# A change to a kernel

A Trainium2 kernel in raw Bass. Each change is traced through the code before it is run; then its result is given, and at the end why.

## The inputs

From the reference program:

~~~python
D_MODEL = 1024
BATCH = 1
SEQ = 1024
DEPTH = 2
DEC_BATCH = 8
DEC_SEQ = 16
PAST_LEN = 256
CHUNK = 64
QBLOCK = 128
N_GROUPS = 4
GROUP_W = D_MODEL // N_GROUPS
MIX_W = N_GROUPS * GROUP_W
EPS = 1e-6
MLA_H = 4
MLA_DN = 64
MLA_DR = 32
MLA_DV = GROUP_W // MLA_H
MLA_R = 128
ROPE_THETA = 10000.0
DIFF_H = 4
DIFF_DH = GROUP_W // (2 * DIFF_H)
SGU_H = 4
SGU_CHUNK = 128
SGU_DC = GROUP_W // SGU_H
GDN_H = 4
GDN_DK = GROUP_W // GDN_H
GDN_DV = GROUP_W // GDN_H
GDN_CONV = 4
GDN_CHUNK = 64
D_FF = 2816
FFN_CONV = 3
T5_BUCKETS = 32
T5_MAX_DIST = 128
IN_COLS = (MLA_H * (MLA_DN + MLA_DR), MLA_R, MLA_DR,
           2 * DIFF_H * DIFF_DH, 2 * DIFF_H * DIFF_DH, 2 * DIFF_H * DIFF_DH,
           GROUP_W, GROUP_W,
           3 * GROUP_W, GROUP_W, GDN_H, GDN_H)
D_IN = sum(IN_COLS)
kernel_name = 'hybrid_streaming_encoder_step'
~~~

The reference program's inputs, by name, type and shape:

~~~text
x_prompt: float32 [1, 1024, 1024]
x_sample: float32 [8, 16, 1024]
cache_mla_latent: float32 [2, 8, 256, 128]
cache_mla_krope: float32 [2, 8, 256, 32]
cache_diff_k: float32 [2, 8, 256, 4, 2, 32]
cache_diff_v: float32 [2, 8, 256, 4, 64]
state_gdn_conv: float32 [2, 8, 3, 768]
state_gdn_s: float32 [2, 8, 4, 64, 64]
state_ffn_conv: float32 [2, 8, 2, 5632]
t5_table: float32 [32, 4]
final_g: float32 [1024]
norm1_g: float32 [2, 1024]
w_in: float32 [2, 1024, 2856]
mla_lat_g: float32 [2, 128]
mla_w_uk: float32 [2, 128, 4, 64]
mla_w_uv: float32 [2, 128, 4, 64]
diff_lam_q1: float32 [2, 32]
diff_lam_k1: float32 [2, 32]
diff_lam_q2: float32 [2, 32]
diff_lam_k2: float32 [2, 32]
diff_sub_g: float32 [2, 64]
sgu_ln_g: float32 [2, 256]
sgu_ln_b: float32 [2, 256]
sgu_w: float32 [2, 4, 128, 128]
sgu_b: float32 [2, 4, 128]
gdn_conv_w: float32 [2, 4, 768]
gdn_a_log: float32 [2, 4]
gdn_dt_bias: float32 [2, 4]
gdn_norm_g: float32 [2, 64]
w_out: float32 [2, 1024, 1024]
norm2_g: float32 [2, 1024]
ffn_w_up: float32 [2, 1024, 5632]
ffn_conv_w: float32 [2, 3, 5632]
ffn_w_down: float32 [2, 2816, 1024]
~~~

## The kernel

This version passes the check below. Parts that the changes do not touch are left out, as marked.

~~~python
from contextlib import ExitStack, contextmanager
import concourse.bass as bass
from concourse import mybir
F32 = mybir.dt.float32
F32R = mybir.dt.float32r
ALU = mybir.AluOpType
ACT = mybir.ActivationFunctionType
AX_X = mybir.AxisListType.X
P = 128
DEPTH = 2
D_MODEL, SEQ, DEC_BATCH, DEC_SEQ, PAST = 1024, 1024, 8, 16, 256
SAMPLE = DEC_BATCH * DEC_SEQ
TOK = SEQ + SAMPLE
KD = D_MODEL // P
TT = TOK // P
PT_TILES = SEQ // P
NB, BLK = 3, TOK // 3
HEADS, HD = 4, 64
MLA_DN, MLA_DR, MLA_R = 64, 32, 128
D_FF = 2816
FF_TILES = D_FF // P
# ... lines 22 to 52 left out
class Link:
    def __init__(self, eng, sem):
        self.eng, self.sem, self.n = eng, sem, 0
    def __call__(self, ins):
        self.n += 1
        ins.then_inc(self.sem, 1)
        self.eng.wait_ge(self.sem, self.n)
WSLOTS, SSLOTS, SLOT = 2, 3, 1056
EARLY = 3
DQK_W, DV_AT, GDN_W, SV_AT, SU_AT, MLA_W, OUT_W, FFN_W = 0, 4, 6, 16, 18, 20, 24, 32
# ... lines 63 to 68 left out
    parts = FF_TILES // 2
    tiles, ups = [], 0
# ... lines 71 to 80 left out
def build(nc, d):
    top = ExitStack()
    with top:
        slab = 212736 // 4
        top.enter_context(nc.sbuf_tensor("slab", [P, slab], F32))
        base = nc.sbuf_base - 4 * slab
        used = {}
        def at(name, shape, byte, dtype=F32):
            used[name] = used.get(name, 0) + 1
            size = 4
            for n in shape[1:]:
                size *= n
            byte = int(byte)
            assert byte % 32 == 0 and byte + size <= 4 * slab, (name, byte, size)
            return nc.alloc_sbuf_tensor_at(name if used[name] == 1 else f"{name}_{used[name]}", shape, dtype,
                                           offset=base + byte)
        def R(rows, more=0):
            return 49152 + int(rows * ROW) // 32 * 32 + more
        par = at("par", [P, PCOLS], 0)
        ones = at("ones", [P, P], 1280)
        ab = at("gdn_ab", [P, TT, 8], 1792)
        gd = at("gdn_g", [P, TT, HEADS], 2080)
        beta = at("gdn_beta", [P, TT, HEADS], 2240)
# ... lines 104 to 106 left out
        ws = at("w_split", [P, SSLOTS, 2, SLOT], 15360 + WSLOTS * SLOT * 4, F32R)
# ... lines 108 to 112 left out
        qT = at("qT", [97, HEADS, TOK], R(30))
# ... lines 114 to 117 left out
        dv = at("dv", [P, TT, 256], R(4))
# ... lines 119 to 121 left out
        o_mla = at("o_mla", [P, 2, TOK], R(14))
        o_diff = at("o_diff", [P, 2, TOK], R(16))
# ... lines 124 to 134 left out
        o_sgu = at("o_sgu", [P, 2, TOK], R(10))
# ... lines 136 to 144 left out
        kq_keep = nc.dram_tensor("kq_keep", (2, P, PT_TILES, 2, 4, P), F32, kind="Internal").ap()
        k_stack = at("k_stack", [P, 4, SEQ], R(24, 21248), F32R)
        q_stack = at("q_stack", [P, 2, 4, P], R(2), F32R)
# ... lines 148 to 156 stand in the diff
            lo, hi = PC[name]
            return par[:, lo + a:(hi if b is None else lo + b)]
        def busy_product(pe, out, w=256):
            pe.matmul(out[:, 0:w], C("ident"), cst[:, CC["upto"][0]:CC["upto"][0] + w], start=True, stop=True)
        def clear(sems):
# ... lines 162 to 170 left out
        def stage(*names):
            with ExitStack() as st:
                sems = [st.enter_context(nc.semaphore(n)) for n in names]
                with nc.Block() as block:
                    yield block, sems
                clear(sems)
# ... lines 177 to 198 left out
        def w_load(sp, l, n):
            if n >= W_TILES:
                return
            if n >= WSLOTS:
                sp.wait_ge(w_lod, n - WSLOTS + 1)
            src, w = w_source(l, n)
            sp.dma_start(wf[:, n % WSLOTS, 0:w], src).then_inc(w_loaded[n % WSLOTS], 16)
# ... lines 206 to 252 left out
        def bank(n, b, r=P):
            return PS[0:r, (n * NB + b) % 6, 0:BLK]
        def sgu_stage(l):
# ... lines 256 to 261 left out
            tmp4 = at("gate_tmp", [P, 4, TT, HEADS], R(26, 10528))
            own = lambda n: "A"
            with stage("sgu_par", "prod_ready", "freed_a", "sv_ready", "sv_freed", "vn_ready", "mix_ready", "mix_done",
                       "sgu_out", "sgu_link", "w_masked", "var_recip", "var_root", "sp_arg", "sp_exp", "qn_in") as (block, sems):
                spar, ready, fa, svr, svf, vnr, mr, md, so, lnk, wm, vrc, vrt, sarg, sexp, qnin = sems
                @block.sync
                def _(sp):
                    sp.dma_start(wsT[:, :, :, :], d["sgu_wT"][l]).then_inc(spar, 16)
                    sp.dma_start(ln[:, :, :], d["sgu_ln"][l]).then_inc(spar, 16)
# ... lines 271 to 282 stand in the diff
                    products(pe, SU_AT, SGU_TILES, ready, {"A": fa}, own)
                    pe.wait_ge(wm, 1)
                    pe.wait_ge(fa, SGU_TILES * NB)
# ... lines 286 to 296 left out
                def _(pool):
                    for n in range(SU_AT, MLA_W + 2):
                        w_low(pool, n)
                @block.scalar
                def _(act):
                    w_high(act, SU_AT)
                    act.wait_ge(svr, TT)
                    w_high(act, SU_AT + 1)
# ... lines 305 to 322 stand in the diff
                    dve.wait_ge(spar, 48)
                    for e, mask in enumerate(("upto", "tri16")):
                        link(dve.tensor_tensor(wsT[:, e], wsT[:, e], C(mask).unsqueeze(1).to_broadcast([P, HEADS, P]),
# ... lines 326 to 338 left out
                    dve.scalar_tensor_tensor(out=tmp4[:, 0], in0=ab[:, :, 0:4], scalar=-1.0, in1=ab[:, :, 0:4],
                                             op0=ALU.mult, op1=ALU.min).then_inc(sarg, 1)
                    dve.wait_ge(vrt, 1)
                    for t in range(TT):
                        link(dve.tensor_scalar(sv[:, t, :], sv[:, t, :], bn[:, t, 6:7], bn[:, t, 7:8],
# ... lines 344 to 349 stand in the diff
                        dve.wait_ge(mr, t + 1)
                        tt = tmp[:, t % 2, :].rearrange("p (a q) -> p a q", a=2)
                        dve.tensor_tensor(tt, PS[:, t % 2, 0:256].rearrange("p (a q) -> p a q", a=2),
# ... lines 353 to 373 stand in the diff
                (aux, ready, fa, fv, lsq, lsum, lready, krready, lnk, kvout, lrc, lrt) = sems
                freed = {"A": fa, "V": fv}
# ... lines 376 to 400 left out
                def _(pe):
                    for n in range(MLA_LATE):
# ... lines 403 to 417 left out
                        if n == QR:
                            lat_sums(pe, range(2, NB))
                @block.gpsimd
# ... lines 421 to 426 stand in the diff
                        if n >= 1:
                            act.wait_ge(ready, NB * n)
# ... lines 429 to 442 left out
                def _(dve):
# ... lines 444 to 465 left out
                    for b in range(NB):
                        dve.wait_ge(ready, QR * NB + b + 1)
# ... lines 468 to 483 stand in the diff
                dst = kq_keep[n % 2, 32 * g:32 * g + 32, :, n // 2, :, :].rearrange("r i s c -> s r i c")
                for s in range(4):
                    src = halves[32 * s:32 * s + 32, e, 0:SEQ].bitcast(F32).rearrange("r (i c) -> r i c", c=P)
# ... lines 487 to 498 left out
        def diff_stage(l, bias_p):
# ... lines 500 to 504 left out
            with stage("prod_ready", "freed_a", "dv_ready", "dv_freed", "lam_link", "lam_exp", "lam_dot", "bias_in",
# ... lines 506 to 512 left out
                def low(eng, b, k):
                    j = b * KD + k
                    cols = slice(b * BLK, (b + 1) * BLK)
                    eng.wait_ge(hh, j + 1)
                    return eng.tensor_tensor(h2[:, 1, k, cols], full[:, j % (2 * KD), :], h2[:, 0, k, cols].bitcast(F32),
                                             ALU.subtract)
                @block.sync
                def _(sp):
# ... lines 521 to 531 left out
                    for n in range(DIFF_TILES):
                        w_load(sp, l, DQK_W + n + 4)
                        sp.wait_ge(split, n + 1)
                        keep_stacked(sp, n, halves[:, n % 2], kept[n % 2])
# ... lines 536 to 545 stand in the diff
                def _(pe):
# ... lines 547 to 607 left out
                def _(dve):
# ... lines 609 to 641 left out
                    for n in range(DIFF_TILES):
# ... lines 643 to 645 left out
                        for b in range(NB):
# ... lines 647 to 650 left out
                            ins = dve.tensor_tensor(halves[:, n % 2, 1, cols], src[:, cols],
# ... lines 652 to 656 left out
                    for t in range(TT):
# ... lines 658 to 664 stand in the diff
                        for c in range(2):
                            pe.matmul(PS[:, 2 * pr + c, :], wuk[:, pr * P:(pr + 1) * P],
                                      latT[:, 512 * c:512 * c + 512], start=True, stop=True).then_inc(wready, 1)
# ... lines 668 to 674 stand in the diff
                def _(act):
                    for pr in range(2):
                        for c in range(2):
                            act.wait_ge(wready, 2 * pr + c + 1)
                            for e in range(2):
                                act.copy(kT[0:64, 2 * pr + e, 512 * c:512 * c + 512],
# ... lines 681 to 689 stand in the diff
                @block.gpsimd
                def _(pool):
                    for hh in range(HEADS):
# ... lines 693 to 700 stand in the diff
        def latent_attention(block, sems, kT, val, Pb, PTb, stat, tail_done):
            s_ready, max_done, p_done, r_ready, w_ready, pt_ready, pt_done, av_done, o_done = sems
# ... lines 703 to 707 left out
            def tiles(p, c):
                return range(4 * c, min(4 * c + 4, pairs[p][0] + 1))
            def S(e):
# ... lines 711 to 818 left out
        class GdnStart:
            SEMS = ("zeroed", "s0_in", "decay_ready")
            LAG = 3
            MASKS = ("ident", "tri64", "neg64", "tri16", "neg16")
            def __init__(self):
                self.dc = at("decay_col", [P, TT, 8], R(22, 2048))
                self.vn = at("v_new", [P, 256], R(22, 39680))
                self.S = at("S", [P, 2, 2, 64], R(22, 40704))
# ... lines 827 to 832 stand in the diff
                pool.memset(self.Sb[:, :, :, :], 0.0).then_inc(self.zeroed, 1)
# ... lines 834 to 847 left out
            def columns(self, dve, link):
                for e, name in enumerate(self.MASKS):
# ... lines 850 to 873 stand in the diff
                    start.take(more)
                def part(ap, b):
                    return ap[:, b * BLK:(b + 1) * BLK]
# ... lines 877 to 879 left out
                def _(sp):
                    for b in range(NB):
                        sp.dma_start(spread[group(b), :], d["consts8"][0:rows, lo:lo + tiles * P]).then_inc(spread_in, 16)
                    if load is not None:
# ... lines 884 to 899 stand in the diff
                        start.decays(pe)
                    pe.wait_ge(eps_ready, 1)
# ... lines 902 to 905 left out
                    for i, n in enumerate(taken):
                        if i < tiles - 1:
                            pe.wait_ge(sq_act, i + 1)
                        else:
# ... lines 910 to 916 stand in the diff
                    for u in range(tiles * NB):
# ... lines 918 to 923 left out
                def _(dve):
                    link = Link(dve, lnk)
                    ins = dve.memset(eps_t[:, :, :], div * eps)
                    if sums_of is not None:
                        link(ins)
                        dve.memset(eps_t[:, PT_TILES, 0:HEADS], div * SUB_EPS)
                        e = eps_t[:, 0:PT_TILES, 0:HEADS]
                        link(dve.tensor_tensor(e, sums_of[:, :, :], sums_of[:, :, :], ALU.mult))
# ... lines 932 to 938 stand in the diff
                        prepare(dve, link)
                    for i, n in enumerate(taken):
                        if parts[n][2] is not None:
                            dve.wait_ge(sq_act, i + 1)
# ... lines 943 to 945 left out
                    for u in range(tiles * NB):
                        n, b = divmod(u, NB)
                        src, scale, _ = parts[n]
# ... lines 949 to 958 left out
        def diff_gdn_stage(l, bias):
# ... lines 960 to 968 left out
            new = at("conv_new", [P, 6, (DEC_BATCH + 1) * pad], R(7, 2112))
# ... lines 970 to 976 left out
# ... lines 977 to 984 stand in the diff
# ... lines 985 to 991 left out
            def weave(attention, projection):
# ... lines 993 to 1000 left out
# ... lines 1001 to 1007 stand in the diff
# ... lines 1008 to 1018 left out
                    def projection():
                        for t in range(ITEMS):
# ... lines 1021 to 1028 left out
                            if j == 0 and 0 <= n < 6:
                                sp.wait_ge(cdone, n + 1)
                                sp.dma_start(y_keep[:, n, LEFT:SEQ], acc[:, LEFT:SEQ]).then_inc(acc_kept, 16)
                                sp.dma_start(y_keep[:, n, SM].rearrange("p (b j) -> p b j", b=DEC_BATCH),
                                             sample_view(acc, GDN_TAPS, 0, DEC_SEQ)).then_inc(acc_kept, 16)
                            n, j = divmod(t - 28, TILE_ITEMS)
                            if j == 0 and 6 <= n < JOIN_TILES:
                                sp.wait_ge(fa, (n + 1) * NB)
# ... lines 1037 to 1056 stand in the diff
                        yield True
# ... lines 1058 to 1309 left out
        def gdn_mix_stage(l, begun):
            order = [0, 2, 1, 3]
# ... lines 1312 to 1318 stand in the diff
            LTn = at("decay_gap_strict", [P, HEADS, 64], R(22, 3648))
# ... lines 1320 to 1326 left out
            W = at("NT_and_T", [P, 3, HEADS, P], R(22, 20032))
# ... lines 1328 to 1339 left out
            with stage(*names) as (block, sems):
# ... lines 1341 to 1349 left out
                def tile_of(k):
                    return PT_TILES if k == 0 else k - 1
# ... lines 1352 to 1355 left out
                def states_before(k):
                    return 0 if k == 0 else ROUNDS + 2 * (k - 1)
# ... lines 1358 to 1375 left out
                def _(sp):
                    sp.wait_ge(st_done, ROUNDS)
# ... lines 1378 to 1387 stand in the diff
                    def masked(e):
                        return near[:, e, :].unsqueeze(1).to_broadcast([P, HEADS, 64])
                    for k in range(TT):
# ... lines 1391 to 1396 left out
                        if k == 1:
                            pool.wait_ge(kb_ready, 1)
                            for b in range(DEC_BATCH):
                                ins = pool.tensor_scalar(ktm[:, b, :], kt[:, 0, :], C("batch_of_row")[:, b:b + 1],
# ... lines 1401 to 1404 left out
                        pool.tensor_tensor(powers(1)[:, :, 64:128], NT0[:, :, :], masked(IDENT),
                                           ALU.add).then_inc(t1_done, 1)
                @block.tensor
                def _(pe):
                    def prep(k, i):
# ... lines 1410 to 1417 stand in the diff
                                for ch in halves:
                                    pe.matmul(PS[ch, 3, o * 64:(o + 1) * 64], gb[:, o, :], tri[:, ch],
# ... lines 1420 to 1624 left out
                def _(dve):
# ... lines 1626 to 1631 left out
                        return ap.rearrange("p (r n) i -> p r (n i)", r=2)
# ... lines 1633 to 1646 stand in the diff
                        cols = slice(t * P, (t + 1) * P)
                        step = 64 if t < PT_TILES else 16
                        if i == 0:
                            dve.wait_ge(er_done, k + 1)
                            for o in range(HEADS):
                                hh = order[o]
                                ins = dve.tensor_scalar(LT[:, o, :], PS[:, 3, o * 64:(o + 1) * 64], dc[:, t, hh:hh + 1],
# ... lines 1654 to 1736 left out
                            add_round(2 * (i - 3) + 1)
# ... lines 1738 to 1761 stand in the diff
                        if u >= 6:
# ... lines 1763 to 1789 stand in the diff
                        w_high(act, OUT_W + n + 2)
                        if n >= 1:
                            for b in range(NB):
# ... lines 1793 to 1797 left out
                                else:
                                    if i >= 2:
                                        act.wait_ge(sqa, i - 1)
                                    act.activation(sq[i % 2][:, :], x[:, n - 1, cols], ACT.Square).then_inc(sqr, 1)
# ... lines 1802 to 1809 stand in the diff
                            for b in range(NB):
                                i = NB * (n - 2) + b
                                pool.wait_ge(sqr, i + 1)
                                pool.wait_ge(sqa, i)
                                pool.tensor_tensor(ss[:, b, :], ss[:, b, :], sq[i % 2][:, :], ALU.add).then_inc(sqa, 1)
# ... lines 1815 to 1822 stand in the diff
                        xs = x[:, n, cols]
                        dve.tensor_tensor(xs, xs, bank(n, b), ALU.add).then_inc(added, 1)
# ... lines 1825 to 1829 left out
        def ffn_stages(l):
            pad = FFN_TAPS - 1
            W, _ = conv_rows(FFN_TAPS)
# ... lines 1833 to 2124 left out
                def _(sp):
                    sp.dma_start(y[:, :, :], y_keep).then_inc(y_moved, 16)
                    sp.wait_ge(y_moved, 16)
# ... lines 2128 to 2347 left out
                def _(sp):
                    for i in range(2 * NB):
                        b, half = divmod(i, 2)
                        ks = slice(KD // 2 * half, KD // 2 * (half + 1))
                        cols = slice(b * BLK, (b + 1) * BLK)
                        sp.wait_ge(rows, KD // 2 * (i + 1))
                        sp.dma_start(d["o_y"][:, ks, cols], yT[:, ks, cols]).then_inc(yo, 16)
                    sp.wait_ge(yo, 32 * NB)
                @block.tensor
                def _(pe):
                    pe.matmul(PS[:, 7, 0:BLK], ones[:, :], ss[:, NB - 1, :], start=True, stop=True).then_inc(smr, 1)
                @block.scalar
                def _(act):
                    act.wait_ge(rcd, 1)
                    act.sqrt(ss[:, NB - 1, :], PS[:, 7, 0:BLK]).then_inc(rtd, 1)
# ... lines 2363 to 2429 left out
                def _(pe):
                    pe.wait_ge(t5_in, 32)
                    pe.matmul(PS[0:HEADS, 0, :], t5[:, :], hot[:, :], start=True, stop=True).then_inc(hot_ready, 1)
                    for b in range(NB - 1):
                        pe.wait_ge(ssr, b + 1)
                        pe.matmul(PS[:, 4 + b, 0:BLK], ones[:, :], ss[:, b, :], start=True, stop=True).then_inc(smr, 1)
                    pe.wait_ge(const_in, 16)
                    pe.wait_ge(t5_read, 16 * 20)
                    for c in range(2):
                        pe.matmul(PS[:, 1 + c, :], C("flip"), fl[:, 512 * c:512 * c + 512], start=True, stop=True)
                    pe.matmul(PS[:, 3, 0:272], C("flip16"), fl[:, 1024:1296], start=True, stop=True).then_inc(flip_ready, 1)
                @block.scalar
                def _(act):
                    for b in range(NB):
                        act.wait_ge(x_in[b], 16)
                        if b >= 2:
                            act.wait_ge(sqd, b - 1)
                        act.activation(sq[:, b % 2], x[:, :, b * BLK:(b + 1) * BLK], ACT.Square).then_inc(sqr, 1)
                    for b in range(NB - 1):
                        act.wait_ge(rcd, b + 1)
                        act.sqrt(ss[:, b, :], PS[:, 4 + b, 0:BLK])
# ... lines 2451 to 2478 left out
        with nc.Fori(0, DEPTH) as l:
# ... lines 2480 to 2513 left out
                def _(pool):
                    pool.memset(own_v[:, :, :], 0.0).then_inc(own_blank, 1)
                    pool.tensor_copy(cache_lT[:, :, PAST:KEYS], latT[:, SM].rearrange("p (b j) -> p b j", b=DEC_BATCH)
                                     ).then_inc(tail_done, 1)
                    pool.wait_ge(tail_done, 1)
                    pool.wait_ge(kept_out, 32)
                    pool.tensor_copy(cache_kr[64:96, :, PAST:KEYS],
                                     krT[64:96, SM].rearrange("p (b j) -> p b j", b=DEC_BATCH)).then_inc(tail_done, 1)
                    pool.wait_ge(tail_done, 2)
                    pool.memset(own_lat[:, :, :], 0.0).then_inc(own_blank, 1)
                latent_attention(block, sems, kT, val, Pb, PTb, stat, tail_done)
            samples_stage(l, lat_s)
            begun = GdnStart()
            head_norm_stage([(y[:, n, :], HD ** -0.5 if n < 2 else 1.0, None) for n in range(4)], 1.0, EPS,
                            start=begun)
# ... lines 2529 to 2534 stand in the diff
                            + [(y[:, n, :], G("gdn_g"), gate_b[:, n, :]) for n in range(2)], HD, EPS, sums_of=s_col,
                            prepare=lambda dve, link: link(dve.tensor_tensor(G("sub_g"), G("sub_g"),
                                                                             G("one_minus_lam"), ALU.mult)),
# ... lines 2538 to 2557 left out
    cols = [q[..., 0:64].reshape(DEPTH, D_MODEL, 256), q[..., 64:96].reshape(DEPTH, D_MODEL, P),
            swapped(q[..., 64:96]).reshape(DEPTH, D_MODEL, P), w[:, :, 384:512], kr, swapped(kr), zero,
            w[:, :, 544:800], w[:, :, 800:1056], w[:, :, 1312:1568], w[:, :, 1824:2592], w[:, :, 2592:2848]]
# ... lines 2561 to 2649 left out
    inv = (np.float32(10000.0) ** (-np.arange(0, 32, 2, dtype=np.float32) / np.float32(32))).astype(np.float32)
# ... lines 2651 to 2685 left out
    return tuple(c(t) for t in (
        yT[None, 0:SEQ], yT[SEQ:].reshape(DEC_BATCH, DEC_SEQ, D_MODEL), lat_p, kr_p, dk_p, dv_p, gc_p, gs_p, fc_p,
        lat_s, kr_s, dk_s, dv_s, gc_s, gs_s, fc_s, sv))
# ... lines 2689 to 2697 left out
~~~

## The check

Each version is built for the chip and then run in the instruction-level simulator with its race detector on. The run must end, and the outputs must be finite and agree with the reference within bounds. A version can fail by a data race, a semaphore race, a deadlock, NaN or inf, wrong values, a read of memory that it has not written, or a refusal by the build. The simulator fills memory that was never written with NaN and refuses most reads of bytes that still belong to an earlier tile.

## Change 1, to the kernel above

~~~diff
--- before.py
+++ after.py
@@ -148,9 +148,11 @@
         kq_row = at("kq_row", [P, 2, 4, P], R(3))
         s_col = at("s_col", [P, PT_TILES, HEADS], R(35, 2176))
         PS = top.enter_context(nc.psum_tensor("PS", [P, 8, 512], F32))
-        keep_names = ("w_in0", "w_in1", "w_hi", "w_lo", "x_moved", "kept_out", "out_done", "y_moved", "split_kept0", "split_kept1", "states_out")
+        keep_names = ("w_in0", "w_in1", "w_hi", "w_lo", "x_moved", "kept_out", "out_done", "y_moved", "split_kept0", "split_kept1", "states_out",
+                      "row_kept0", "row_kept1")
         lsem = [top.enter_context(nc.semaphore(n)) for n in keep_names]
-        w_loaded, (w_hid, w_lod, x_moved, kept_out, out_done, y_moved, kept0, kept1, states_out) = lsem[0:2], lsem[2:]
+        w_loaded, (w_hid, w_lod, x_moved, kept_out, out_done, y_moved, kept0, kept1, states_out,
+                   *row_kept) = lsem[0:2], lsem[2:]
         def C(name):
             return cst[:, CC[name][0]:CC[name][1]]
         def G(name, a=0, b=None):
@@ -271,12 +273,15 @@
                     sp.dma_start(sb[:, :, :, :], d["sgu_b"][l]).then_inc(spar, 16)
                     for n in range(SV_AT + 4, MLA_W + 4):
                         w_load(sp, l, n)
+                    sp.wait_ge(row_kept[0], 32)
+                    sp.wait_ge(row_kept[1], 32)
                     for hh in range(HEADS):
                         sp.dma_start(qT[0:64, hh, :], qn_keep[64 * (hh % 2):64 * (hh % 2) + 64, hh // 2, :]).then_inc(qnin, 16)
                     sp.wait_ge(vnr, TT)
                     sp.dma_start(d["o_sv"][l], sv[:, TT - 1, :]).then_inc(so, 16)
                     sp.wait_ge(so, 16)
                     sp.wait_ge(qnin, 16 * HEADS)
+                    sp.wait_ge(out_done, 48)
                 @block.tensor
                 def _(pe):
                     token_products(pe, SV_AT, 264, svr, svf)
@@ -305,18 +310,18 @@
                     w_high(act, MLA_W)
                     act.wait_ge(vrc, 1)
                     act.sqrt(bn[:, :, 7], bn[:, :, 7]).then_inc(vrt, 1)
+                    act.wait_ge(sarg, 1)
+                    act.activation(tmp4[:, 1], tmp4[:, 0], ACT.Exp)
+                    act.activation(tmp4[:, 2], ab[:, :, 4:8], ACT.Exp, scale=-1.0)
+                    act.activation(tmp4[:, 3, 0, :], G("a_log"), ACT.Exp).then_inc(sexp, 1)
+                    act.wait_ge(sexp, 1)
+                    act.activation(tmp4[:, 1], tmp4[:, 1], ACT.Ln, bias=1.0).then_inc(sexp, 1)
                     for n in range(SGU_TILES):
                         for b in range(NB):
                             act.wait_ge(ready, n * NB + b + 1)
                             act.copy(suT[:, n, b * BLK:(b + 1) * BLK], bank(n, b)).then_inc(fa, 1)
                         if n == 0:
                             w_high(act, MLA_W + 1)
-                    act.wait_ge(sarg, 1)
-                    act.activation(tmp4[:, 1], tmp4[:, 0], ACT.Exp)
-                    act.activation(tmp4[:, 2], ab[:, :, 4:8], ACT.Exp, scale=-1.0)
-                    act.activation(tmp4[:, 3, 0, :], G("a_log"), ACT.Exp).then_inc(sexp, 1)
-                    act.wait_ge(sexp, 1)
-                    act.activation(tmp4[:, 1], tmp4[:, 1], ACT.Ln, bias=1.0).then_inc(sexp, 1)
                 @block.vector
                 def _(dve):
                     link = Link(dve, lnk)
@@ -344,6 +349,14 @@
                                                ALU.subtract, ALU.mult))
                         link(dve.tensor_tensor(sv[:, t, :], sv[:, t, :], ln[:, 0, :], ALU.mult))
                         dve.tensor_tensor(sv[:, t, :], sv[:, t, :], ln[:, 1, :], ALU.add).then_inc(vnr, 1)
+                    dve.wait_ge(sexp, 2)
+                    link(dve.scalar_tensor_tensor(out=tmp4[:, 1], in0=ab[:, :, 0:4], scalar=0.0, in1=tmp4[:, 1],
+                                                  op0=ALU.max, op1=ALU.add))
+                    link(dve.scalar_tensor_tensor(out=gd[:, :, :], in0=tmp4[:, 1], scalar=-1.0,
+                                                  in1=tmp4[:, 3, 0, :].unsqueeze(1).to_broadcast([P, TT, HEADS]),
+                                                  op0=ALU.mult, op1=ALU.mult))
+                    link(dve.tensor_scalar(tmp4[:, 2], tmp4[:, 2], 1.0, None, ALU.add))
+                    dve.reciprocal(beta[:, :, :], tmp4[:, 2])
                     dve.wait_ge(fa, SGU_TILES * NB)
                     for t in range(TT):
                         cols = slice(t * P, (t + 1) * P)
@@ -353,21 +366,21 @@
                                           sb[:, int(t == TT - 1)], ALU.add).then_inc(md, 1)
                         dve.wait_ge(md, t + 1)
                         dve.tensor_tensor(suT[:, :, cols], tt, suT[:, :, cols], ALU.mult)
-                    dve.wait_ge(sexp, 2)
-                    link(dve.scalar_tensor_tensor(out=tmp4[:, 1], in0=ab[:, :, 0:4], scalar=0.0, in1=tmp4[:, 1],
-                                                  op0=ALU.max, op1=ALU.add))
-                    link(dve.scalar_tensor_tensor(out=gd[:, :, :], in0=tmp4[:, 1], scalar=-1.0,
-                                                  in1=tmp4[:, 3, 0, :].unsqueeze(1).to_broadcast([P, TT, HEADS]),
-                                                  op0=ALU.mult, op1=ALU.mult))
-                    link(dve.tensor_scalar(tmp4[:, 2], tmp4[:, 2], 1.0, None, ALU.add))
-                    dve.reciprocal(beta[:, :, :], tmp4[:, 2])
+        cosT = at("cosT", [P, TOK], R(24))
+        sinT = at("sinT", [P, TOK], R(25))
+        t1 = at("rope_t1", [P, NB, BLK], R(26))
+        LAT, KR, QR, QS = 0, 1, 2, 3
+        def turn_queries(dve, link, b):
+            cols = slice(b * BLK, (b + 1) * BLK)
+            link(dve.scalar_tensor_tensor(out=bank(QS, b), in0=bank(QS, b), scalar=(MLA_DN + MLA_DR) ** -0.5,
+                                          in1=sinT[:, cols], op0=ALU.mult, op1=ALU.mult))
+            for hh in range(HEADS):
+                ins = dve.tensor_tensor(qT[64:96, hh, cols], t1[32 * hh:32 * hh + 32, b, :],
+                                        bank(QS, b)[32 * hh:32 * hh + 32], ALU.add)
+            return ins
         def mla_stage(l):
-            cosT = at("cosT", [P, TOK], R(24))
-            sinT = at("sinT", [P, TOK], R(25))
-            t1 = at("rope_t1", [P, NB, BLK], R(26))
             sq = at("lat_sq", [P, NB, BLK], R(27))
             tk = at("rope_tk", [64, BLK], R(35))
-            LAT, KR, QR, QS = 0, 1, 2, 3
             own = lambda n: "V" if n in (KR, QR, QS) else "A"
             with stage("mla_aux", "prod_ready", "freed_a", "freed_v", "lat_sq_ready", "lat_sum", "lat_ready", "kr_ready",
                        "mla_link", "kv_out", "lat_recip", "lat_root") as (block, sems):
@@ -421,6 +434,11 @@
                 def _(pool):
                     for n in range(MLA_W + 2, OUT_W + 2):
                         w_low(pool, n)
+                    pool.wait_ge(w_lod, OUT_W + 2)
+                    for half in range(2):
+                        cols = slice(64 * half, 64 * half + 64)
+                        pool.memset(qT[96:97, :, 0:SEQ].rearrange("p h (i c) -> p h i c", c=P)[:, :, :, cols],
+                                    1.0 - half)
                 @block.scalar
                 def _(act):
                     def split(n):
@@ -468,16 +486,9 @@
                         dve.scalar_tensor_tensor(out=t1[:, b, :], in0=bank(QR, b), scalar=scale,
                                                  in1=cosT[:, b * BLK:(b + 1) * BLK], op0=ALU.mult,
                                                  op1=ALU.mult).then_inc(fv, 1)
-                    for b in range(NB):
+                    for b in range(NB - 1):
                         dve.wait_ge(ready, QS * NB + b + 1)
-                        link(dve.scalar_tensor_tensor(out=bank(QS, b), in0=bank(QS, b), scalar=scale,
-                                                      in1=sinT[:, b * BLK:(b + 1) * BLK], op0=ALU.mult,
-                                                      op1=ALU.mult))
-                        for hh in range(HEADS):
-                            ins = dve.tensor_tensor(qT[64:96, hh, b * BLK:(b + 1) * BLK],
-                                                    t1[32 * hh:32 * hh + 32, b, :],
-                                                    bank(QS, b)[32 * hh:32 * hh + 32], ALU.add)
-                        ins.then_inc(fv, 1)
+                        turn_queries(dve, link, b).then_inc(fv, 1)
         def keep_stacked(sp, n, halves, done):
             for g in range(4):
                 e = g % 2 if n < 2 else g // 2
@@ -536,10 +547,7 @@
                         if n == 1:
                             sp.wait_ge(fa, 2 * NB)
                             sp.dma_start(d["o_dk"][l], dkT[:, :, :]).then_inc(out_done, 16)
-                    w_load(sp, l, GDN_W + 2)
                     sp.wait_ge(out_done, 16)
-                    sp.wait_ge(dvf, TT)
-                    sp.dma_start(d["o_dv"][l], dv[:, :, :]).then_inc(out_done, 16)
                     sp.wait_ge(bin_, 16)
                     sp.wait_ge(cin, 32)
                 @block.tensor
@@ -658,7 +666,8 @@
                         dve.wait_ge(dvr, t + 1)
                         dve.tensor_copy(dv[:, t, :], PS[:, 6 + t % 2, 0:256]).then_inc(dvf, 1)
         def expand_stage(kT, val, lat_s):
-            with stage("wide_ready", "wide_freed", "turned") as (block, (wready, wfreed, tready)):
+            with stage("wide_ready", "wide_freed", "turned", "expand_link") as (block, (wready, wfreed, tready, lnk)):
+                VAL = (4, 7)
                 @block.tensor
                 def _(pe):
                     for pr in range(2):
@@ -668,7 +677,7 @@
                     for t in range(PT_TILES):
                         if t >= 4 and t % 2 == 0:
                             pe.wait_ge(wfreed, t // 2 - 1)
-                        pe.matmul(PS[:, 4 + (t // 2) % 2, 256 * (t % 2):256 * (t % 2) + 256],
+                        pe.matmul(PS[:, VAL[(t // 2) % 2], 256 * (t % 2):256 * (t % 2) + 256],
                                   latT[:, t * P:(t + 1) * P], wuv[:, :], start=True, stop=True).then_inc(wready, 1)
                     pe.transpose(PS[:, 6, 0:P], latT[:, SM], C("ident")).then_inc(tready, 1)
                 @block.scalar
@@ -681,9 +690,10 @@
                                          PS[64 * e:64 * e + 64, 2 * pr + c, :])
                 @block.vector
                 def _(dve):
+                    turn_queries(dve, Link(dve, lnk), NB - 1)
                     for t in range(0, PT_TILES, 2):
                         dve.wait_ge(wready, 4 + t + 2)
-                        dve.tensor_copy(val[:, t:t + 2, :], PS[:, 4 + (t // 2) % 2, :].rearrange(
+                        dve.tensor_copy(val[:, t:t + 2, :], PS[:, VAL[(t // 2) % 2], :].rearrange(
                             "p (a c) -> p a c", a=2)).then_inc(wfreed, 1)
                     dve.wait_ge(tready, 1)
                     dve.tensor_copy(lat_s[:, :], PS[:, 6, 0:P])
@@ -693,8 +703,6 @@
                         pool.tensor_copy(kT[64:96, hh, :], krT[64:96, 0:SEQ])
                     for half in range(2):
                         cols = slice(64 * half, 64 * half + 64)
-                        pool.memset(qT[96:97, :, 0:SEQ].rearrange("p h (i c) -> p h i c", c=P)[:, :, :, cols],
-                                    1.0 - half)
                         pool.memset(kT[96:97, :, :].rearrange("p h (i c) -> p h i c", c=P)[:, :, :, cols],
                                     NEG * half)
         ATT_SEMS = ("s_ready", "max_done", "p_done", "r_ready", "w_ready", "pt_ready", "pt_done", "av_done", "o_done")
@@ -827,6 +835,11 @@
                 self.Sb = at("gdn_Sb", [P, DEC_BATCH, 2, P], R(31.3))
                 self.qd = at("q_decayed", [P, self.LAG + 1, 2, P], R(20))
                 self.near = at("chunk_masks", [P, 5, 64], R(22, 5696))
+                self.gb = at("g_wide", [P, HEADS, 64], R(22, 0))
+            def widen(self, dve, t):
+                for o, hh in enumerate((0, 2, 1, 3)):
+                    ins = dve.tensor_copy(self.gb[:, o, :], gd[:, t, hh:hh + 1].to_broadcast([P, 64]))
+                return ins
             def take(self, sems):
                 self.zeroed, self.s0_in, self.decay_ready = sems
             def clear(self, pool):
@@ -850,24 +863,37 @@
                     for c in range(2):
                         ch = slice(64 * c, 64 * c + 64)
                         dve.tensor_copy(self.near[ch, e, :], C(name)[ch, ch])
+                self.widen(dve, PT_TILES)
                 dve.memset(self.vn[:, :], 0.0)
                 dve.memset(self.S[:, :, :, :], 0.0)
                 dve.wait_ge(self.decay_ready, 1)
                 link(dve.tensor_copy(self.dc[:, :, :], PS[:, 3, 384:384 + 8 * TT].rearrange("p (t c) -> p t c", c=8)))
                 link(dve.tensor_tensor(self.dc[:, :, 4:8], self.dc[:, :, 4:8], self.dc[:, :, 0:4], ALU.subtract))
+        o_hi = at("o_hi", [P, 4, 2, TOK], R(27.5), F32R)
+        o_lo = at("o_lo", [P, 4, 2, TOK], R(19.5), F32R)
+        pieces = (o_mla, o_diff, o_sgu, y[:, 0:2, :])
+        PLACE = (2, 0, 3, 1)
+        def piece_high(act, e, b):
+            cols = slice(b * BLK, (b + 1) * BLK)
+            return act.copy(o_hi[:, PLACE[e], :, cols], pieces[e][:, :, cols])
+        def piece_low(eng, e, b):
+            cols = slice(b * BLK, (b + 1) * BLK)
+            return eng.tensor_tensor(o_lo[:, PLACE[e], :, cols], pieces[e][:, :, cols],
+                                     o_hi[:, PLACE[e], :, cols].bitcast(F32), ALU.subtract)
         def head_norm_stage(parts, div, eps, prepare=None, sums_of=None, load=None, start=None):
             tiles, BACK = len(parts), 6
             rows = 2 * tiles
             taken = [n for n in range(tiles) if parts[n][2] is not None]
             taken += [n for n in range(tiles) if parts[n][2] is None]
-            sq = at("head_sq", [P, tiles, TOK], R(24))
-            spread = at("head_spread", [96, tiles * P], R(28))
-            inv = at("head_inv", [96, BLK], R(28, 2048))
-            rcp = at("head_recip", [96, BLK], R(28, 3584))
-            eps_t = at("head_eps", [P, TT, 32], R(29.2))
+            free, aside = ((24, 25, 26, 27), 28) if start is not None else ((20, 21, 27.5, 28.5), 12)
+            sq = tuple(at("head_sq", [P, TOK], R(r)) for r in free)
+            spread = at("head_spread", [96, tiles * P], R(aside))
+            inv = at("head_inv", [96, BLK], R(aside, 2048))
+            rcp = at("head_recip", [96, BLK], R(aside, 3584))
+            eps_t = at("head_eps", [P, TT, 32], R(aside + 1.2))
             lo = C8["head_get"][0]
             with stage("eps_ready", "sq_act", "sq_dve", "sum_ready", "recip_done", "root_done", "back_ready", "norm_done",
-                       "head_link", "spread_in", *(start.SEMS if start else ())) as (
+                       "head_link", "spread_in", *(start.SEMS if start else ("early_high",))) as (
                     block, (eps_ready, sq_act, sq_dve, sum_ready, recip_done, root_done, back_ready, norm_done, lnk,
                             spread_in, *more)):
                 if start:
@@ -884,16 +910,30 @@
                         load(sp)
                     elif start is not None:
                         start.load(sp)
-                if start is not None:
-                    @block.gpsimd
-                    def _(pool):
+                @block.gpsimd
+                def _(pool):
+                    if start is not None:
                         start.clear(pool)
+                    else:
+                        for i, e in enumerate((0, 2)):
+                            for b in range(NB):
+                                pool.wait_ge(more[0], NB * i + b + 1)
+                                piece_low(pool, e, b)
                 @block.scalar
                 def _(act):
                     for n in taken[:-1]:
-                        act.activation(sq[:, n, :], parts[n][0], ACT.Square).then_inc(sq_act, 1)
+                        act.activation(sq[n][:, :], parts[n][0], ACT.Square).then_inc(sq_act, 1)
+                    if start is None:
+                        act.wait_ge(states_out, 32)
+                        act.wait_ge(eps_ready, 1)
+                        for b in range(NB):
+                            piece_high(act, 0, b).then_inc(more[0], 1)
                     act.wait_ge(recip_done, 1)
                     act.activation(inv[:, :], rcp[:, :], ACT.Sqrt, scale=float(div)).then_inc(root_done, 1)
+                    if start is None:
+                        act.wait_ge(kept_out, 48)
+                        for b in range(NB):
+                            piece_high(act, 2, b).then_inc(more[0], 1)
                 @block.tensor
                 def _(pe):
                     if start is not None:
@@ -910,7 +950,7 @@
                             pe.wait_ge(sq_dve, 1)
                         for b in range(NB):
                             mm = pe.matmul(PS[group(b), 0, 0:BLK], C("head_put")[:, 8 * n:8 * n + rows],
-                                           part(sq[:, n, :], b), start=False, stop=(i == tiles - 1), skip_group_check=True)
+                                           part(sq[n][:, :], b), start=False, stop=(i == tiles - 1), skip_group_check=True)
                     mm.then_inc(sum_ready, 1)
                     pe.wait_ge(spread_in, 16 * NB)
                     pe.wait_ge(root_done, 1)
@@ -932,7 +972,7 @@
                         ins = dve.tensor_scalar(e, e, div * SUB_EPS, None, ALU.mult)
                     ins.then_inc(eps_ready, 1)
                     n = taken[-1]
-                    dve.tensor_tensor(sq[:, n, :], parts[n][0], parts[n][0], ALU.mult).then_inc(sq_dve, 1)
+                    dve.tensor_tensor(sq[n][:, :], parts[n][0], parts[n][0], ALU.mult).then_inc(sq_dve, 1)
                     if start is not None:
                         start.columns(dve, link)
                     if prepare is not None:
@@ -977,8 +1017,7 @@
             LEFT, STEP, CONV_AT = 576, 3, 26
             names = ("s_ready", "max_done", "p_done", "w_ready", "pt_ready", "pt_done", "av_done",
                      "o_done", "diff_link", "kq_in", "stacked", "aux_in", "prod_ready", "freed_a",
-                     "pads_ready", "conv_left", "conv_done", "state_kept", "state_out", "gdn_link", "left_kept", "acc_kept",
-                     "row_kept0", "row_kept1")
+                     "pads_ready", "conv_left", "conv_done", "state_kept", "gdn_link", "left_kept", "acc_kept")
             def S(c):
                 return PS[:, 2 * c:2 * c + 2, :].rearrange("p a b -> p (a b)")
             def turns(i):
@@ -1001,7 +1040,7 @@
                 assert next(attention, None) is None
             with stage(*names) as (block, sems):
                 (s_ready, max_done, p_done, w_ready, pt_ready, pt_done, av_done, o_done, dlnk, kq_in,
-                 stacked, aux, ready, fa, pads, cleft, cdone, kept, sout, glnk, left_kept, acc_kept, *row_kept) = sems
+                 stacked, aux, ready, fa, pads, cleft, cdone, kept, glnk, left_kept, acc_kept) = sems
                 @block.sync
                 def _(sp):
                     def attention():
@@ -1037,20 +1076,19 @@
                                 dst = gate_keep[:, n - 6, :] if n < GDN_TILES else qn_keep[:, n - GDN_TILES, :]
                                 sp.dma_start(dst, row[:, n % 2, 0:TOK]).then_inc(row_kept[n % 2], 16)
                             yield True
+                    w_load(sp, l, GDN_W + 2)
                     sp.dma_start(old[:, :, :], d["c_gconv"][l]).then_inc(aux, 16)
+                    sp.dma_start(d["o_dv"][l], dv[:, :, :]).then_inc(out_done, 16)
                     sp.wait_ge(kept0, 512)
                     sp.wait_ge(kept1, 512)
                     stack_load(sp, 0, kq_in)
                     w_load(sp, l, GDN_W + 3)
                     weave(attention(), projection())
                     sp.wait_ge(kept, 6)
-                    sp.dma_start(d["o_gconv"][l], new[:, :, :]).then_inc(sout, 16)
-                    sp.wait_ge(sout, 16)
                     sp.wait_ge(out_done, 32)
+                    sp.dma_start(d["o_gconv"][l], new[:, :, :]).then_inc(out_done, 16)
                     sp.wait_ge(left_kept, 16 * 6)
                     sp.wait_ge(acc_kept, 32 * 6)
-                    sp.wait_ge(row_kept[0], 32)
-                    sp.wait_ge(row_kept[1], 32)
                 @block.gpsimd
                 def _(pool):
                     def attention():
@@ -1312,7 +1350,7 @@
             LAG = begun.LAG
             dc, vn, S, Sb, qd = begun.dc, begun.vn, begun.S, begun.Sb, begun.qd
             near = begun.near
-            gb = at("g_wide", [P, HEADS, 64], R(22, 0))
+            gb = begun.gb
             TF = at("T_last", [P, HEADS, 64], R(22, 1024))
             ec = at("exp_col", [P, TT, 8], R(22, 2336))
             LT = at("decay_gap", [P, HEADS, 64], R(22, 2624))
@@ -1378,10 +1416,6 @@
                     for r in range(2):
                         rows = slice(64 * r, 64 * r + 64)
                         sp.dma_start(d["o_gs_s"][l, rows], Sb[rows, :, :, 64 * r:64 * r + 64]).then_inc(states_out, 16)
-                    sp.wait_ge(st_done, states_before(TT))
-                    for r in range(2):
-                        rows = slice(64 * r, 64 * r + 64)
-                        sp.dma_start(d["o_gs_p"][l, rows], S[rows, 0, :, :]).then_inc(states_out, 16)
                 @block.gpsimd
                 def _(pool):
                     pool.memset(W[:, 0, :, 64:128], 0.0).then_inc(blanked, 1)
@@ -1410,8 +1444,8 @@
                         t = tile_of(k)
                         cols = slice(t * P, (t + 1) * P)
                         if i == 0:
-                            pe.wait_ge(g_wide_ready, k + 1)
                             if k >= 1:
+                                pe.wait_ge(g_wide_ready, k)
                                 pe.wait_ge(n0_done, k)
                             tri = C("tri64" if t < PT_TILES else "tri16")
                             for o in range(HEADS):
@@ -1633,14 +1667,8 @@
                     def widen(k):
                         if k >= TT:
                             return
-                        t = tile_of(k)
-                        if k >= 1:
-                            dve.wait_ge(dec_ready, k)
-                        for o in range(HEADS):
-                            hh = order[o]
-                            ins = dve.tensor_copy(gb[:, o, :], gd[:, t, hh:hh + 1].to_broadcast([P, 64]))
-                        ins.then_inc(g_wide_ready, 1)
-                    widen(0)
+                        dve.wait_ge(dec_ready, k)
+                        begun.widen(dve, tile_of(k)).then_inc(g_wide_ready, 1)
                     def prep(k, i):
                         t, v = tile_of(k), k % LAG
                         vq = LAG if k == 0 else v
@@ -1738,24 +1766,16 @@
                     walk(prep, level, scan)
         def out_stage(l):
             units = [(n, b) for n in range(KD) for b in range(NB)]
-            o_hi = at("o_hi", [P, KD, TOK], R(27.5), F32R)
-            o_lo = at("o_lo", [P, KD, TOK], R(19.5), F32R)
             sq = (at("out_sq_even", [P, BLK], 13696), at("out_sq_odd", [P, BLK], R(19)))
             gain = G("norm2_g")
-            pieces = (o_mla, o_diff, o_sgu, y[:, 0:2, :])
-            with stage("prod_ready", "added", "o_high", "o_low", "o_low_pool", "sq_ready", "sq_added", "h_hi") as (
-                    block, (ready, added, ohi, olo, olp, sqr, sqa, hh)):
+            with stage("prod_ready", "added", "o_high", "o_low", "sq_ready", "sq_added", "h_hi") as (
+                    block, (ready, added, ohi, olo, sqr, sqa, hh)):
                 @block.sync
                 def _(sp):
                     for n in range(OUT_W + 4, FFN_W + 4):
                         w_load(sp, l, n)
                 @block.tensor
                 def _(pe):
-                    def piece_ready(b, e):
-                        if e == 0:
-                            pe.wait_ge(olp, b + 1)
-                        else:
-                            pe.wait_ge(olo, 3 * b + e)
                     for u, (n, b) in enumerate(units):
                         if b == 0:
                             pe.wait_ge(w_lod, OUT_W + n + 1)
@@ -1763,27 +1783,20 @@
                             pe.wait_ge(added, u - 5)
                         cols = slice(b * BLK, (b + 1) * BLK)
                         slot = (OUT_W + n) % SSLOTS
-                        order = (2, 3, 0, 1, 4, 5, 6, 7)
+                        order = (0, 1, 4, 5, 2, 3, 6, 7)
                         for i, k in enumerate(order):
-                            if n == 0 and k % 2 == 0:
-                                piece_ready(b, k // 2)
+                            e = k // 2
+                            if n == 0 and k in (2, 6):
+                                pe.wait_ge(olo, 2 * b + 1 + (1, 3).index(e))
                             mm = split_product(pe, bank(n, b), ws[:, slot, 0, k * P:(k + 1) * P],
-                                               ws[:, slot, 1, k * P:(k + 1) * P], o_hi[:, k, cols],
-                                               o_lo[:, k, cols], i == 0, i == KD - 1)
+                                               ws[:, slot, 1, k * P:(k + 1) * P], o_hi[:, PLACE[e], k % 2, cols],
+                                               o_lo[:, PLACE[e], k % 2, cols], i == 0, i == KD - 1)
                         mm.then_inc(ready, 1)
-                def high(eng, e, b):
-                    cols = slice(b * BLK, (b + 1) * BLK)
-                    return eng.copy(o_hi[:, 2 * e:2 * e + 2, cols], pieces[e][:, :, cols])
-                def low(eng, e, b):
-                    cols = slice(b * BLK, (b + 1) * BLK)
-                    eng.wait_ge(ohi, 4 * b + (1, 0, 2, 3)[e] + 1)
-                    return eng.tensor_tensor(o_lo[:, 2 * e:2 * e + 2, cols], pieces[e][:, :, cols],
-                                             o_hi[:, 2 * e:2 * e + 2, cols].bitcast(F32), ALU.subtract)
                 @block.scalar
                 def _(act):
                     for b in range(NB):
-                        for e in (1, 0, 2, 3):
-                            high(act, e, b).then_inc(ohi, 1)
+                        for e in (1, 3):
+                            piece_high(act, e, b).then_inc(ohi, 1)
                     for n in range(KD):
                         if n >= 1:
                             act.wait_ge(ready, NB * n)
@@ -1802,8 +1815,6 @@
                                 act.mul(h2[:, 0, n - 1, cols], x[:, n - 1, cols], gain[:, n - 1:n]).then_inc(hh, 1)
                 @block.gpsimd
                 def _(pool):
-                    for b in range(NB):
-                        low(pool, 0, b).then_inc(olp, 1)
                     for n in range(KD):
                         w_low(pool, OUT_W + n + 2)
                         if n >= 2:
@@ -1815,8 +1826,9 @@
                 @block.vector
                 def _(dve):
                     for b in range(NB):
-                        for e in range(1, 4):
-                            low(dve, e, b).then_inc(olo, 1)
+                        for i, e in enumerate((1, 3)):
+                            dve.wait_ge(ohi, 2 * b + i + 1)
+                            piece_low(dve, e, b).then_inc(olo, 1)
                     for u, (n, b) in enumerate(units):
                         cols = slice(b * BLK, (b + 1) * BLK)
                         dve.wait_ge(ready, u + 1)
@@ -2529,6 +2541,9 @@
             gdn_mix_stage(l, begun)
             def gather_sgu(sp):
                 sp.dma_start(o_sgu[:, :, :], sgu_keep).then_inc(kept_out, 16)
+                for r in range(2):
+                    rows = slice(64 * r, 64 * r + 64)
+                    sp.dma_start(d["o_gs_p"][l, rows], begun.S[rows, 0, :, :]).then_inc(states_out, 16)
                 sp.wait_ge(kept_out, 48)
                 sp.wait_ge(states_out, 64)
             head_norm_stage([(o_diff[:, n, :], G("sub_g"), None) for n in range(2)]
~~~

### Trace

1. Hunks in order.
- `row_kept0/1` become kept semaphores.
- sgu: `sp` waits `row_kept` 32 each and `out_done` 48; the gate math on `tmp4`, `gd`, `beta` moves earlier on `act` and `dve`.
- `cosT`, `sinT`, `t1` and `turn_queries` move to build scope.
- mla: pool sets `qT[96:97]`; the turn of QS covers b = 0, 1 only.
- diff: `w_load(GDN_W + 2)` and the `o_dv` store leave.
- expand: the last turn uses bank 5; `VAL = (4, 7)`.
- `GdnStart`: gains `gb` and `widen`.
- `o_hi`, `o_lo`, `PLACE`, `piece_high`, `piece_low` become shared.
- head_norm: new places for `sq`, `spread`, `inv`, `rcp`, `eps_t`; early pieces 0 and 2, with waits on `states_out` and `kept_out`.
- diff_gdn: `o_dv` and `o_gconv` stores use `out_done`.
- gdn_mix: `o_gs_p` leaves, `widen(0)` leaves.
- out: pieces 1 and 3 only.
- The `o_gs_p` stores enter `gather_sgu`, on `states_out`.

2. Row semaphores. The printed rows n = 6..9 give two stores per parity, 32 each. `sp.wait_ge(row_kept[0], 32)` and its twin stand before the `qn_keep` reads in sgu, so the DRAM read is ordered. Whether sgu writes over `row` earlier depends on lines left out.

3. `out_done`. `o_dk` gives 16 and is awaited. `o_dv` gives 32, and `sp.wait_ge(out_done, 32)` now precedes the `o_gconv` store, which gives 48, awaited in sgu. Each wait is a full total of what has been issued. `dv` was written in diff_stage, before that block's end. Any later absolute wait on `out_done` is in left-out lines.

4. Gate math: can the new order block? `dve` raises `sarg` before it waits `vrt`; `act` raises `vrt` before it waits `sarg`. `act` then waits its own `sexp` 1, raises 2 and goes on to the bank copies. `dve` waits `sexp` 2 and then `fa`, and `act` needs nothing more from `dve` for those copies. No cycle. The dependent `dve` steps remain linked.

5. Late query turn. bank(QS, 2) is (9 + 2) % 6 = 5. Expand writes banks 0..3 for keys, 4 and 7 for values, 6 for the transpose. Bank 5 is therefore untouched until `turn_queries(..., NB - 1)`, and `act` reads only 0..3. The in-place product is linked before the four adds. `t1[:, 2]` and `sinT` sit at R(26) and R(25); the places of `kT` and `val` are left out.

6. `qT[96:97]` memset: partition 96 is apart from `dve`'s 64..95. The `w_lod` target OUT_W + 2 = 26 equals the count after tile 25, which the same pool loop issues, so it is reachable.

7. `gb`: `begun.widen` fills tile 8 in the earlier block at R(22), 1024 bytes, below `sq` at R(24). In gdn_mix, PE for k = 0 needs no wait; for k = 1 it waits 1, raised by widen(1); for k = 8 it waits 8. The counts agree.

8. Layout of the second head_norm. A row of 4608 bytes makes R(35.5) = 49152 + 163584 = 212736, exactly the slab's end, where `o_hi` (8 rows from 27.5) ends. Place 0 is 27.5..29.5, place 1 29.5..31.5, place 2 31.5..33.5, place 3 33.5..35.5. `sq` for the y parts uses 27.5..29.5, free of early pieces 0 (place 2) and 2 (place 3). `o_lo` early pieces cover 23.5..27.5, clear of `sq` at 20..22. `s_col` is R(35) + 2176..2304, inside place 3; its reads precede `eps_ready`, and `act.wait_ge(eps_ready, 1)` comes before either early high piece. `rcp` ends at R(13) + 512 and `eps_t` starts at R(13) + 896. The owners of rows 12 and 13 are left out.

9. What do early pieces overwrite from gdn_mix? `S` is at R(22, 40704) = R(30) + 3840, 1024 bytes, ending at R(31) + 256, below R(31.5). `Sb` is at R(31.3), 8192 bytes, up to about R(33.08). `piece_high(act, 0, b)` writes R(31.5)..R(33.5), so it falls on `Sb`. `Sb` is the source of the two `o_gs_s` stores in gdn_mix, each `.then_inc(states_out, 16)`. That sync block ends right after issuing them, with no `states_out` wait.

10. The guard is `act.wait_ge(states_out, 32)`. Who can raise it? Two `o_gs_s` stores give 32. `gather_sgu`, passed as `load` and run by `sp` in this same block, issues two `o_gs_p` stores, also +16 each on `states_out`. Between the `o_gs_s` and `o_gs_p` issues, `sp` waits for nothing on `states_out`; its wait for 64 comes after all four. So 64 increments may be in flight while `act` asks for 32. The two `o_gs_p` stores alone, or a mix such as 10 + 6 + 8 + 8, satisfy it.

11. Does queue order rescue this? The Trainium skill's page "DMA: Bandwidth & Descriptors" says completion is not FIFO per issuing engine, and that two in-flight DMAs sharing one semaphore let a lower threshold pass before the earlier DMA has landed. `act` has no order with `sp`'s issue of `o_gs_p` either; its other waits before `piece_high(act, 0, b)` are `eps_ready` and the barrier. The wait can thus be met by different increments, and the overwrite of `Sb` under a live read would follow. The same block's `kept_out` wait of 48 is that semaphore's full total, so it has no such gap.

12. Remaining places. early_high: `act` raises 1..3 for e = 0 and 4..6 for e = 2; pool waits 3i + b + 1, matching. Out stage: `ohi` waits 2b + i + 1; PE waits `olo` 2b + 1 at k = 2 and 2b + 2 at k = 6; k = 0, 1, 4, 5 were finished in the prior block. `out_sq_odd` at R(19) is 1536 bytes, below R(19.5).

13. Weighing. Counts, banks and sizes that can be formed close. The fault is `states_out`: an intermediate threshold of 32 while four stores from two stages share the semaphore. The ambiguous wait is met first; the write over `Sb` is its consequence. The expected report is a semaphore race at `act.wait_ge(states_out, 32)`, with a data race on `Sb` as the second possibility.

Verdict before the run: it fails with a semaphore race (chance of passing: 17 in 100).

### Result

The version failed with a semaphore race.

~~~text
SemaphoreRace: SP (I-9497) increments semaphore 110:states_out from 32 to 48 and is not ordered after Activation (I-9525)'s wait for it >= 32, which can be met by SP (I-6776) (incremented it to 16), SP (I-6781) (incremented it to 32) and also by SP (I-6781) (incremented it to 32) and this update: on hardware the wait may pass after either.
~~~

## Trying a fix

Step 10 found this fault. Activation (I-9525) is `act.wait_ge(states_out, 32)`; the rise from 32 to 48 is SP's I-9497, an `o_gs_p` store; I-6776 and I-6781 are `o_gs_s`. The repair must order both `o_gs_p` increments after those two; `gather_sgu` issues them.

~~~diff
--- before.py
+++ after.py
@@ -2542,4 +2542,5 @@
             def gather_sgu(sp):
                 sp.dma_start(o_sgu[:, :, :], sgu_keep).then_inc(kept_out, 16)
+                sp.wait_ge(states_out, 32)
                 for r in range(2):
                     rows = slice(64 * r, 64 * r + 64)
~~~

The wait at 32 in `gather_sgu` holds both `o_gs_p` stores until both `o_gs_s` stores have landed, so their increments follow every increment that `act` counts. The final total stays 64. The new wait needs nothing from this block, so no cycle appears. The remaining risk is a hidden second fault: the places of `gate_b` and `row` are left out, and the out stage and second layer may not have run yet. Chance of passing: 76 in 100.

The patched version passed the check.

The run confirms that both `o_gs_p` increments now follow the two that `act` counts; the patched version was not run on a chip. The patch cures the fault and gives up only the overlap of the `o_gs_p` stores with the `o_gs_s` stores. The try's "must order" is too strong: a semaphore of their own for the `o_gs_p` stores would also do. No hunk was tested alone.

## Why change 1 failed

A wait on DMA increments for a count below what may be in flight is safe only if each uncounted increment is ordered after the wait or after the increments it counted. The Trainium skill's DMA page gives the ground: completion is not FIFO per issuing engine. Before the change, the printed wait was for the full 64. On a chip `act` could overwrite `Sb` while it is still being stored, which harms `o_gs_s`; not run.

The trace in hindsight. The trace's verdict was right. Steps 9 to 11 decided it: `Sb` under the early piece, four stores on one semaphore, and no order between `act`'s wait and `sp`'s later issue. Recounted: R(31.3) is byte 193376, plus 8192 is 201568, about R(33.08); R(31.5) is 194304, so the overlap holds. R(35.5) is 212736. Bank (9 + 2) % 6 is 5. Steps 2, 3, 5 and 8 left the owners of `row`, later waits on `out_done`, the places of `kT` and `val`, and rows 12 and 13 to left-out lines. The patched version keeps all of those lines, so in the simulator they raise nothing. Step 13's possible data race on `Sb` follows from the same wait and goes with the repair.

To carry over. When a change adds a wait below a shared semaphore's full total, or moves stores next to such a wait, list every increment that can be in flight at the wait, those issued later by another engine in the same block included.
